# A change to a kernel

A Trainium2 kernel in raw Bass. Each change is traced through the code before it is run; then its result is given, and at the end why.

## The inputs

From the reference program:

~~~python
D_MODEL = 2048
BATCH = 1
SEQ = 256
DEPTH = 1
MLA_HEADS = 8
MLA_Q_RANK = 768
MLA_KV_RANK = 512
MLA_NOPE = 128
MLA_ROPE = 64
MLA_V = 128
ROPE_THETA = 10000.0
Q_BLOCK = 128
NSA_HEADS = 8
NSA_GROUPS = 2
NSA_HPG = NSA_HEADS // NSA_GROUPS
NSA_DK = 192
NSA_DV = 128
CMP_LEN = 32
CMP_STRIDE = 16
CMP_HIDDEN = 256
SLC_LEN = 64
SLC_TOPN = 16
WINDOW = 512
N_BRANCH = 3
NSA_Q_BLOCK = 64
REL_BUCKETS = 32
REL_MAX_DIST = 128
D_FF = 5632
EPS = 1e-6
MIX_WIDTH = MLA_HEADS * MLA_V + NSA_HEADS * NSA_DV
IN_SPLITS = (
    MLA_Q_RANK,
    MLA_KV_RANK,
    MLA_ROPE,
    NSA_HEADS * NSA_DK,
    N_BRANCH * NSA_GROUPS * NSA_DK,
    N_BRANCH * NSA_GROUPS * NSA_DV,
    NSA_HEADS * N_BRANCH,
)
D_IN = sum(IN_SPLITS)
kernel_name = 'hybrid_mla_nsa_macaron_adaln'
_drawn_inputs = setup_inputs
def setup_inputs(seed: int = 0) -> dict:
    key = jax.random.key(seed)
    keys = iter(jax.random.split(key, 40))
    L, D = DEPTH, D_MODEL
    def nrm(shape, s=1.0):
        return jax.random.normal(next(keys), shape, jnp.float32) * s
    def w(shape, fan_in, s=1.0):
        return nrm(shape, s * fan_in ** -0.5)
    def gain(shape):
        return 1.0 + nrm(shape, 0.02)
    return {
        'x': nrm((BATCH, SEQ, D)),
        'c': nrm((BATCH, D)),
        'w_ada': w((L, D, 9 * D), D, 0.5),
        'b_ada': nrm((L, 9 * D), 0.02),
        'norm_ffn1': gain((L, D)),
        'w1_gate': w((L, D, D_FF), D),
        'w1_up': w((L, D, D_FF), D),
        'w1_down': w((L, D_FF, D), D_FF),
        'norm_mix': gain((L, D)),
        'w_in': w((L, D, D_IN), D),
        'mla_q_norm': gain((L, MLA_Q_RANK)),
        'w_uq': w((L, MLA_Q_RANK, MLA_HEADS * (MLA_NOPE + MLA_ROPE)), MLA_Q_RANK),
        'mla_kv_norm': gain((L, MLA_KV_RANK)),
        'w_ukv': w((L, MLA_KV_RANK, MLA_HEADS * (MLA_NOPE + MLA_V)), MLA_KV_RANK),
        'pe_cmp_k': nrm((L, CMP_LEN, NSA_DK), 0.1),
        'w_cmp_k1': w((L, CMP_LEN * NSA_DK, CMP_HIDDEN), CMP_LEN * NSA_DK),
        'w_cmp_k2': w((L, CMP_HIDDEN, NSA_DK), CMP_HIDDEN),
        'pe_cmp_v': nrm((L, CMP_LEN, NSA_DV), 0.1),
        'w_cmp_v1': w((L, CMP_LEN * NSA_DV, CMP_HIDDEN), CMP_LEN * NSA_DV),
        'w_cmp_v2': w((L, CMP_HIDDEN, NSA_DV), CMP_HIDDEN),
        'rel_bias': nrm((REL_BUCKETS, NSA_HEADS), 0.1),
        'w_out': w((L, MIX_WIDTH, D), MIX_WIDTH),
        'norm_ffn2': gain((L, D)),
        'w2_gate': w((L, D, D_FF), D),
        'w2_up': w((L, D, D_FF), D),
        'w2_down': w((L, D_FF, D), D_FF),
        'norm_final': gain((D,)),
    }
def setup_inputs(seed=0):
    import zlib
    import numpy as np
    out = dict(_drawn_inputs(seed))
    spreads = {}
    factors = {'b_ada': 3.779,
     'norm_ffn1': 8.0,
     'norm_mix': 8.0,
     'mla_q_norm': 8.0,
     'mla_kv_norm': 8.0,
     'pe_cmp_k': 8.0,
     'w_cmp_k1': 3.644,
     'w_cmp_k2': 3.633,
     'pe_cmp_v': 40.092,
     'rel_bias': 24.502,
     'norm_ffn2': 23.001,
     'norm_final': 8.504}
    for name, (base, spread) in spreads.items():
        noise = np.random.default_rng([zlib.crc32(name.encode()), seed]).standard_normal(out[name].shape)
        drawn = base * np.exp(spread * noise) if base else spread * noise
        out[name] = __import__('jax').numpy.asarray(drawn.astype(out[name].dtype))
    for name, factor in factors.items():
        out[name] = (out[name] * factor).astype(out[name].dtype)
    return out
~~~

## The kernel

This version passes the check below. Parts that the changes do not touch are left out, as marked.

~~~python
from contextlib import ExitStack
import numpy as np
import concourse.bass as bass
from concourse import mybir
P = 128
F32 = mybir.dt.float32
F32R = mybir.dt.float32r
ALU = mybir.AluOpType
ACT = mybir.ActivationFunctionType
AX = mybir.AxisListType
D, SEQ, FF = 2048, 256, 5632
TT = SEQ // P
KD = D // P
KF = FF // P
CW = 512
Q_RANK, KV_RANK, ROPE, NOPE, VD = 768, 512, 64, 128, 128
HEADS = 8
DK = NOPE + ROPE
GROUPS, HPG = 2, 4
CMP_LEN, CMP_STRIDE, CMP_HID = 32, 16, 256
N_CMP = (SEQ - CMP_LEN) // CMP_STRIDE + 1
BUCKETS, MAX_DIST = 32, 128
EPS = 1e-6
SCALE = float(DK) ** -0.5
MASKED = -1e30
CMP_IN_REACH = [min(N_CMP, ((t + 1) * P - CMP_LEN) // CMP_STRIDE + 1) for t in range(TT)]
C_Q, C_KV, C_KR = 0, Q_RANK, Q_RANK + KV_RANK
C_NQ = C_KR + ROPE
C_NK = C_NQ + HEADS * DK
C_NV = C_NK + 3 * GROUPS * DK
C_NG = C_NV + 3 * GROUPS * VD
D_IN = C_NG + HEADS * 3
LAST_W = D_IN - (D_IN // CW) * CW
RING = 4
ADA_CHUNKS = 9 * D // CW
START_CHUNKS = 8
START_STEPS = 9
HALF = KD // 2
HALVES = 2 * START_CHUNKS
CMP_PANELS = 24
STAGES = {"gu0": (FF // CW, KD), "dn0": (D // CW, KF // 2), "win": (D_IN // CW + 1, KD // 2),
          "uq": (HEADS * DK // CW, Q_RANK // P // 2), "ukv": (HEADS * 2 * P // CW, KV_RANK // P // 2),
          "wout": (D // CW, KD // 2), "gu1": (FF // CW, KD), "dn1": (D // CW, KF // 2)}
def slot_of(stage, j, last):
    if stage in ("uq", "ukv"):
        return min(range(RING), key=lambda s: last[s])
    panels = STAGES[stage][1]
    whole = panels // RING * RING
    if panels == whole:
        return j % RING
    return j % RING if j < whole - RING else (j - whole + RING) % (RING - 1)
def count_panels():
    table, uses, last, n = {}, [0] * RING, [None] * RING, 0
    for stage, (units, panels) in STAGES.items():
        for u in range(units):
            for j in range(panels):
                s = slot_of(stage, j, last)
                uses[s] += 1
                table[stage, u, j] = (n, uses[s], last[s], s)
                last[s] = n
# ... lines 61 to 67 stand in the diff
             + [("win", u, [0]) for u in (1, 3, 5, 7)] + [("late", 0, [1]), ("late", 1, [0])]
             + [("gu1", u, [0]) for u in range(1, 5)])
    q = START_CHUNKS
    for stage, u, accs in where:
        of[stage, u] = [(q + e, a) for e, a in enumerate(accs)]
        q += len(accs)
    assert q == ADA_CHUNKS
    before, steps, uses, last, step = {}, {}, [0, 0], [None, None], 0
    for (stage, _), chunks in of.items():
        for q, a in chunks:
            if stage in ("start", "dn0"):
                before[q] = (uses[a], last[a], None if last[a] is None else steps[last[a]] + 1)
            else:
                before[q] = (uses[a], q - 1, step - KD + 1)
            uses[a] += 1
            last[a] = q
            steps[q] = step
            step += START_STEPS if stage == "start" else KD
    steps[ADA_CHUNKS] = step
    return of, before, steps
PANELS = count_panels()
ADA_OF, ADA_BEFORE, ADA_STEPS = count_chunks()
LATE = ADA_OF["late", 0][0][0]
class Unit:
    def __init__(self, stage, first, i=None, step=1, times=1):
        self.stage, self.first, self.i, self.step, self.times = stage, first, i, step, times
    def at(self, f):
        v = [f(self.first + r * self.step) for r in range(self.times)]
        if self.i is None or self.times == 1:
            return v[0]
        by = v[1] - v[0]
        assert all(b - a == by for a, b in zip(v, v[1:])), (self.stage, v)
        return self.i * by + v[0]
    def done(self, j):
        return self.at(lambda u: PANELS[self.stage, u, j][0] + 1)
    def slot(self, j):
        return PANELS[self.stage, self.first, j][3]
    def landed(self, j):
        return self.at(lambda u: 16 * PANELS[self.stage, u, j][1])
    def slot_free(self, j):
        if PANELS[self.stage, self.first, j][2] is None:
            return None
        return self.at(lambda u: PANELS[self.stage, u, j][2] + 1)
def units(eng, stage, first, last, step=1):
    times = (last - first) // step
    assert times * step == last - first
    with eng.Fori(0, times) as i:
        for e in range(step):
            yield Unit(stage, first + e, i, step, times)
def before(U):
    return Unit(U.stage, U.first - 1, U.i, U.step, U.times)
def part(U, ring, s):
    if U.stage == "win" and U.first == STAGES["win"][0] - 1:
        return ring[:, s, :].rearrange("p (k n) -> p k n", k=2)[:, :, 0:LAST_W]
    return ring[:, s, :]
def bucket_table():
    dist = SEQ - 1 - np.arange(384)
    n = np.maximum(dist, 0)
    exact = BUCKETS // 2
    nf = np.maximum(n, 1).astype(np.float32)
    large = exact + (np.log(nf / np.float32(exact)) / np.float32(np.log(MAX_DIST / exact))
                     * np.float32(BUCKETS - exact)).astype(np.int32)
    bucket = np.where(n < exact, n, np.minimum(large, BUCKETS - 1))
    table = np.zeros((BUCKETS + 1, 384), np.float32)
    table[bucket, np.arange(384)] = 1.0
    table[:, dist < 0] = 0.0
    table[BUCKETS, dist < 0] = MASKED
    return table
def rope_table():
    inv = np.float32(10000.0) ** (-np.arange(0, ROPE, 2, dtype=np.float32) / np.float32(ROPE))
    ang = np.arange(SEQ, dtype=np.float32)[:, None] * inv[None, :]
    both = np.stack([np.cos(ang), np.sin(ang)], 1).astype(np.float32)
    return np.ascontiguousarray(both.reshape(TT, P, 2, ROPE // 2).transpose(1, 0, 2, 3))
def decoder_layer(nc, x, c, w_ada, b_ada, norm_ffn1, w1_gate, w1_up, w1_down, norm_mix, w_in,
                  mla_q_norm, w_uq, mla_kv_norm, w_ukv, pe_cmp_k, w_cmp_k1, w_cmp_k2, pe_cmp_v,
                  w_cmp_v1, w_cmp_v2, rel_bias, w_out, norm_ffn2, w2_gate, w2_up, w2_down,
                  norm_final, out):
# ... lines 145 to 157 left out
    with ExitStack() as ctx:
# ... lines 159 to 170 left out
        VROWS = {"ffn1": 0, "mix": 16, "ffn2": 32, "q": 48, "kv": 54, "c": 58}
# ... lines 172 to 260 left out
        acc_turned, mod_done = sem("acc_turned"), sem("mod_done")
# ... lines 262 to 270 left out
        nrm = {n: {m: sem(f"{m}_{n}") for m in to_rstd + to_T} for n in ("ffn1", "mix", "ffn2", "mla")}
# ... lines 272 to 286 left out
        NORM_OF = {"gu0": "ffn1", "win": "mix", "gu1": "ffn2", "wout": "o"}
        ada_after = {"gu0": 4, "dn0": 4, "win": 0, "gu1": 4}
        NBANKS = {"ffn1": 1, "mix": 3, "ffn2": 2, "mla": 2, "o": 3}
# ... lines 290 to 292 left out
        SHIFT_OF = {"ffn1": 0, "mix": 3, "ffn2": 6}
        RSTD_USE = {"ffn1": 1, "mix": 2, "ffn2": 3}
# ... lines 295 to 300 left out
        def ada_use(q, p):
            return 2 * (q - START_CHUNKS) + p // RING + 1 + (CMP_PANELS // RING if q >= LATE else 0)
# ... lines 303 to 316 left out
        def _(sp):
# ... lines 318 to 369 left out
            for q in range(START_CHUNKS // 2):
# ... lines 371 to 438 left out
        def _(pool):
# ... lines 440 to 462 left out
            for r in range(KD // 2):
                round_lo("ffn1", r, (hT_hi, hT_lo), 2 * r)
# ... lines 465 to 478 left out
            pool.wait_ge(mod_done, LATE)
# ... lines 480 to 491 left out
        def _(pe):
# ... lines 493 to 511 left out
            def turn_ada(U, e):
# ... lines 513 to 515 left out
                if not (U.stage == "start" and U.first == 0):
                    pe.wait_ge(mod_done, q)
# ... lines 518 to 520 left out
            def start_half(i):
                q = i // 2
                if i == 0:
                    pe.wait_ge(silu_c_done, 2)
                if i % 2 == 0 and q >= 2:
                    pe.wait_ge(acc_step, START_STEPS * (q - 1))
                pe.wait_ge(half_landed[i % RING], 16 * (i // RING + 1))
                for kk in range(HALF):
                    k, g = i % 2 * HALF + kk, kk % 4
                    mm = pe.matmul(ps[32 * g:32 * g + 32, ROW_BANK[q % 2], :], silu_pad[:, k, :],
                                   ada_half[:, i % RING, kk * CW:(kk + 1) * CW], start=k < 4, stop=k >= KD - 4)
                mm.then_inc(half_used, 1)
            def turn_norm(n, r, src):
                nb = NBANKS[n]
                if r >= nb:
                    pe.wait_ge(nrm[n]["T_lo_done" if n == "o" else "tmp_done"], r - nb + 1)
                if n == "o" and r < HEADS // 2:
                    pe.wait_ge(A["o_done"], 2 * (NSA + 2 * r + 2))
                elif n == "o":
                    pe.wait_ge(A["cmp_o"], 2 * r + 2)
                for kk in range(2):
                    for t in range(TT):
                        dst = ps[:, T_BANK + r % nb, (kk * TT + t) * P:(kk * TT + t + 1) * P]
                        mm = pe.transpose(dst, src(2 * r + kk, t), ident[:, :])
                mm.then_inc(nrm[n]["turned"], 1)
            def x_tile(k, t):
                return x_sb[:, t, k * P:(k + 1) * P]
            def spread_rstd(n, bank):
                pe.wait_ge(nrm[n]["xn_done"], 1)
                for t in range(TT):
                    mm = pe.matmul(ps[:, bank, t * P:(t + 1) * P], ones[:, :], diag_r[:, t, :], start=True, stop=True)
                mm.then_inc(rstd_mm, 1)
            def rounds_ahead(n, r, src=x_tile):
                ahead = r + NBANKS[n] - 1
                if r >= 1 and ahead < KD // 2:
                    turn_norm(n, ahead, src)
            def turn_products(f, U):
                pe.wait_ge(gu[f]["prod_done"], U.at(lambda u: 2 * u + 2))
                for b in range(2):
                    for kk in range(2):
                        for t in range(TT):
                            mm = pe.transpose(ps[:, T_BANK + b, (kk * TT + t) * P:(kk * TT + t + 1) * P],
                                              act_sg[:, t, (2 * b + kk) * P:(2 * b + kk + 1) * P], ident[:, :])
                    mm.then_inc(gu[f]["prod_turned"], 1)
            def gate_up_unit(f, U, fresh):
                prev = None if U.first == 0 else before(U)
                for j in range(KD):
                    if fresh:
                        r = j // 2
                        if j % 2 == 0:
                            rounds_ahead(NORM_OF[U.stage], r)
                            pe.wait_ge(nrm[NORM_OF[U.stage]]["T_lo_done"], r + 1)
                    elif j == 0:
                        pe.wait_ge(gu[f]["silu_done"], U.at(lambda u: 2 * u))
                    elif j == 1:
                        pe.wait_ge(gu[f]["prod_done"], U.at(lambda u: 2 * u))
                    panel(U, j, (hT_hi, hT_lo), j // 2 * 2, 2 * (j % 2), j < 2, j >= KD - 2)
                    if j == 13 and (U.stage, U.first) in ADA_OF:
                        turn_ada(U, 0)
                    if not fresh and j == 1:
                        turn_products(f, prev)
            def gate_broadcast(f, c):
                pe.wait_ge(gat[f]["diag_done"], c + 1)
                if c > 0:
                    pe.wait_ge(gat[f]["gate_b_done"], c)
                pe.matmul(ps[:, MISC_BANK, :], ones[:, :], norm_tmp[:, c % 2, :], start=True, stop=True).then_inc(gat[f]["gate_mm"], 1)
            def down_unit(f, U):
                stage, L = U.stage, STAGES[U.stage][1]
                done = res[stage]["bank_read"]
                for j in range(L):
                    if j == L - 2 and U.first == 0:
                        pe.wait_ge(gu[f]["actT_lo_done"], 2 * (FF // CW))
                    def tile_ready(t):
                        if j == 0 and U.first > 0:
                            pe.wait_ge(done, U.at(lambda u: 2 * (u - 1) + t + 1))
                        elif j == 0:
                            pe.wait_ge(gu[f]["silu_done"], 2 * (FF // CW))
                    panel(U, j, (act_hi, act_lo), 2 * j, 0, j == 0, j == L - 1, tile_ready=tile_ready)
                    if j == 20 and f == 0:
                        turn_ada(U, 1)
                    if j == 1 and U.first == 0:
                        turn_products(f, Unit(f"gu{f}", FF // CW - 1))
                    if j == 14 and f == 0:
                        turn_ada(U, 0)
                    if U.first == 0 and j in (8, 10, 12, 14):
                        gate_broadcast(2 * f, (j - 8) // 2)
            pe.wait_ge(const_landed, 16 * 10)
            pe.transpose(ps[:, MISC_BANK, 0:NV], v_rows[:, :], ident[0:NV, 0:NV]).then_inc(v_turned, 1)
            def turn_start(q):
                turn_ada(Unit("start", q), 0)
            def first_panel(j):
                if j % 2 == 0:
                    pe.wait_ge(nrm["ffn1"]["T_lo_done"], j // 2 + 1)
                panel(Unit("gu0", 0), j, (hT_hi, hT_lo), j // 2 * 2, 2 * (j % 2), j < 2, j >= KD - 2)
            start_half(0)
            start_half(1)
            pe.wait_ge(rel_rep_set, 1)
            for h in range(HEADS + 1):
                if h >= 4:
                    pe.wait_ge(rev_done, h - 3)
                pe.matmul(ps[:, h % 4, 0:384], rel_rep[:, h, :], bucket_sb[:, :], start=True, stop=True)\
# ... lines 622 to 647 stand in the diff
            def first_rounds(n, src, added=None):
                for r in range(NBANKS[n]):
                    if added is not None:
                        pe.wait_ge(added, 2 * (r // 2) + 2)
                    turn_norm(n, r, src)
                    if r == 0 and n in RSTD_USE:
                        spread_rstd(n, MISC_BANK)
            for U in units(pe, "gu0", 1, FF // CW):
                gate_up_unit(0, U, False)
            down_unit(0, Unit("dn0", 0))
            for U in units(pe, "dn0", 1, D // CW):
                down_unit(0, U)
            def project_in(U, width=CW):
                L = STAGES["win"][1]
                for j in range(L):
                    def tile_ready(t):
                        if j == 0 and U.first > 0:
                            pe.wait_ge(copied["win"], U.at(lambda u: 2 * (u - 1) + t + 1))
                        elif j == 0:
                            pe.wait_ge(res["dn0"]["bank_read"], 2 * (D // CW))
                    if U.first == 0:
                        rounds_ahead("mix", j)
                        pe.wait_ge(nrm["mix"]["T_lo_done"], j + 1)
                    panel(U, j, (hT_hi, hT_lo), 2 * j, 0, j == 0, j == L - 1, width, tile_ready)
                    if j == 0 and U.first > 0 and U.first % 2 == 0:
                        turn_ada(before(U), 0)
            pe.wait_ge(mod_done, ADA_OF["win", 1][0][0])
            first_rounds("mix", x_tile, res["dn0"]["x_added"])
            project_in(Unit("win", 0))
            for U in units(pe, "win", 1, STAGES["win"][0] - 1, 2):
                project_in(U)
            def turn_keys(r):
                for i in range(2):
                    for t in range(TT):
                        k0 = C_NK + (2 * r + i) * DK
                        cols = slice(i * SEQ + t * P, i * SEQ + (t + 1) * P)
                        pe.transpose(ps[:, KEY_BANK[r], cols], proj[:, t, k0:k0 + P], ident[:, :])
                        mm = pe.transpose(ps[0:ROPE, KEY_BANK[r] + 1, cols], proj[:, t, k0 + P:k0 + DK], ident[:, :])
                mm.then_inc(A["k_turned"], 1)
            id32 = ident[0:CMP_LEN, 0:CMP_LEN]
            pe.transpose(ps[:, MISC_BANK, 0:32], pe_sb[:, 0:P], id32)
            pe.transpose(ps[0:ROPE, MISC_BANK, 32:64], pe_sb[:, P:DK], id32)
            pe.transpose(ps[:, MISC_BANK, 64:96], pe_sb[:, DK:DK + VD], id32).then_inc(A["pe_turned"], 1)
            pe.wait_ge(copied["win"], 2 * ((C_NV - 1) // CW + 1))
            pe.wait_ge(nrm["mix"]["tmp_done"], KD // 2)
            turn_keys(0)
            turn_keys(1)
            project_in(Unit("win", STAGES["win"][0] - 1), LAST_W)
            pe.wait_ge(A["kT_copied"], 2)
            pe.wait_ge(A["kT64_copied"], 2)
            turn_keys(2)
            pe.wait_ge(copied["win"], 2 * ((C_NV + GROUPS * VD - 1) // CW + 1))
            for g in range(GROUPS):
                for t in range(TT):
                    mm = pe.transpose(ps[:, 2, g * SEQ + t * P:g * SEQ + (t + 1) * P],
                                      proj[:, t, C_NV + g * VD:C_NV + (g + 1) * VD], ident[:, :])
            mm.then_inc(A["v_turned_c"], 1)
            pe.wait_ge(mod_done, LATE)
            pe.wait_ge(A["cmp_pads_set"], 3)
            for m in range(CMP_PANELS):
                which, l0 = m // 8, m % 8 * 4
                if m % 8 == 0:
                    pe.wait_ge(A["kpe_done"], (4, 8, 12)[which])
                pe.wait_ge(ada_landed[m % RING], 16 * (2 * (LATE - START_CHUNKS) + m // RING + 1))
                blocks, rows = ((kpe128, P), (kpe64, ROPE), (vpe, P))[which]
                for l in range(4):
                    mm = pe.matmul(ps[32 * l:32 * l + 32, 6 + which // 2, 0:CMP_HID], blocks[:, l0 + l, :],
                                   ada_raw[0:rows, m % RING, l * CMP_HID:(l + 1) * CMP_HID],
                                   start=m in (0, 16), stop=m in (15, 23))
                mm.then_inc(A["cw_used"], 1)
                if m % 3 == 2 and m >= 8 and m < 23:
                    r = (m - 8) // 3
                    if r == 0:
                        pe.wait_ge(A["kT_copied"], 3)
                        pe.wait_ge(A["kT64_copied"], 3)
                        pe.wait_ge(nrm["mla"]["xn_done"], 4)
                    c0 = C_Q if r < 3 else C_KV - 6 * P
                    turn_norm("mla", r, lambda k, t: proj[:, t, c0 + k * P:c0 + (k + 1) * P])
# ... lines 726 to 836 left out
            def turn_p(u):
# ... lines 838 to 840 left out
                elif u == 0:
                    pe.wait_ge(mod_done, LATE + 1)
# ... lines 843 to 886 left out
                if 0 <= s - 2 < last:
                    turn_p(s - 2)
                if s == last + 1:
                    cmp_times_v(0)
                if 0 <= s - 3 < last:
                    times_v(s - 3)
            def o_tile(k, t):
                return (o_mla if k < HEADS else o_nsa)[:, t, k % HEADS * VD:(k % HEADS + 1) * VD]
            def project_out(U):
                L = STAGES["wout"][1]
                for j in range(L):
                    def tile_ready(t):
                        if j == 0 and U.first > 0:
                            pe.wait_ge(res["wout"]["bank_read"], U.at(lambda u: 2 * (u - 1) + t + 1))
                        elif j == 0:
                            pe.wait_ge(A["o_done"], 2 * last)
                    if U.first == 0:
                        rounds_ahead("o", j, o_tile)
                        pe.wait_ge(nrm["o"]["T_lo_done"], j + 1)
                        if 2 <= j <= 5:
                            gate_broadcast(1, j - 2)
                    panel(U, j, (hT_hi, hT_lo), 2 * j, 0, j == 0, j == L - 1, CW, tile_ready)
                    if U.first == 0 and j == 0:
                        cmp_times_v(1)
                    if U.first == 0 and j == 6:
                        turn_ada(Unit("late", 1), 0)
            pe.wait_ge(A["pT_copied"], last)
            first_rounds("o", o_tile)
            project_out(Unit("wout", 0))
            for U in units(pe, "wout", 1, STAGES["wout"][0]):
                project_out(U)
            first_rounds("ffn2", x_tile, res["wout"]["x_added"])
            pe.wait_ge(res["wout"]["bank_read"], 2 * (D // CW))
            gate_up_unit(1, Unit("gu1", 0), True)
            for a, b in ((1, 5), (5, FF // CW)):
                for U in units(pe, "gu1", a, b):
                    gate_up_unit(1, U, False)
            down_unit(1, Unit("dn1", 0))
            for U in units(pe, "dn1", 1, D // CW):
                down_unit(1, U)
        @block.scalar
        def _(act):
            def hi(U, j):
                s = U.slot(j)
                act.wait_ge(raw_landed[s], U.landed(j))
                free = U.slot_free(j)
                if free is not None:
                    act.wait_ge(mm_done, free)
                act.activation(part(U, w_hi, s), part(U, raw, s), ACT.Copy).then_inc(hi_done, 1)
            def silu(f, U):
                act.wait_ge(mm_done, U.done(KD - 2))
                for t in range(TT):
                    act.activation(act_sg[:, t, :], ps[:, t, :], ACT.Silu).then_inc(gu[f]["silu_done"], 1)
            def actT(f, U):
                for b in range(2):
                    act.wait_ge(gu[f]["prod_turned"], U.at(lambda u: 2 * u + b + 1))
                    at = U.at(lambda u: (4 * u + 2 * b) * SEQ)
                    act.activation(act_hi[:, :, :].rearrange("p k n -> p (k n)")[:, bass.ds(at, CW)],
                                   ps[:, T_BANK + b, :], ACT.Copy).then_inc(gu[f]["actT_hi_done"], 1)
            def load_root_table():
                act.activation(stat[:, 5, 3:4], ones[:, 0:1], ACT.Sqrt)
            def root(n, w):
                act.wait_ge(nrm[n]["mean"], 1)
                act.activation(stat[:, 2, 0:w], stat[:, 1, 0:w], ACT.Sqrt).then_inc(nrm[n]["root"], 1)
            def x_squares(n, added, U):
                c0 = U.at(lambda u: u * CW)
                for t in range(TT):
                    if added is not None:
                        act.wait_ge(added, U.at(lambda u: 2 * u + t + 1))
                    act.activation(norm_tmp[:, t, :], x_sb[:, t, bass.ds(c0, CW)], ACT.Square,
                                   accum_out=x_sq[:, t, bass.ds(U.at(lambda u: u), 1)]).then_inc(nrm[n]["squares"], 1)
                act.wait_ge(nrm[n]["squares"], U.at(lambda u: 2 * u + 2))
            def round_hi(n, r, T, k):
                if n == "o":
                    act.wait_ge(nrm[n]["turned"], r + 1)
                    src = ps[:, T_BANK + r % NBANKS[n], :]
                else:
# ... lines 964 to 969 stand in the diff
                    ins.then_inc(shifted, 1)
                    act.wait_ge(shifted, r + 1)
                if n in ("mix", "ffn2"):
                    for kk in range(2):
                        ins = act.activation(T[:, k + kk, :], src[:, kk * SEQ:(kk + 1) * SEQ], ACT.Identity,
                                             bias=shift_col(n, k + kk))
                else:
                    ins = act.activation(T[:, k:k + 2, :].rearrange("p k n -> p (k n)"), src, ACT.Copy)
                ins.then_inc(nrm[n]["T_hi_done"], 1)
            def copy_rstd(n, bank):
                act.wait_ge(rstd_mm, RSTD_USE[n])
                act.activation(rstd_b[:, :], ps[:, bank, 0:SEQ], ACT.Copy).then_inc(rstd_b_done, 1)
            def gate_copy(f, c, dst, factor):
                act.wait_ge(gat[f]["gate_mm"], c + 1)
                act.activation(dst[:, c * CW:(c + 1) * CW], ps[:, MISC_BANK, :], ACT.Copy, scale=factor)\
                   .then_inc(gat[f]["gate_b_done"], 1)
            def copy_out(stage, U, dst, bank, width=CW):
                at = U.at(lambda u: u * CW)
                for t in range(TT):
                    wait_products(act, U, t)
                    act.activation(dst[:, t, bass.ds(at, width)], ps[:, bank + t, 0:width], ACT.Copy)\
                       .then_inc(copied[stage], 1)
            dma = act.dma_start
            dma(ident[:, :], ident_c).then_inc(const_landed, 16)
            for name, v in (("ffn1", norm_ffn1), ("mix", norm_mix), ("ffn2", norm_ffn2), ("q", mla_q_norm),
                            ("kv", mla_kv_norm), ("c", c)):
                n = v.shape[1] // P
                dma(v_rows[VROWS[name]:VROWS[name] + n, :], v[0].rearrange("(k p) -> k p", p=P))\
                    .then_inc(const_landed, 16)
            dma(bucket_sb[:, :], bucket_c).then_inc(const_landed, 16)
            dma(pe_sb[:, 0:DK], pe_cmp_k[0]).then_inc(const_landed, 16)
            dma(pe_sb[:, DK:DK + VD], pe_cmp_v[0]).then_inc(const_landed, 16)
            act.wait_ge(rel_set, 2)
            dma(rel_sb[0:BUCKETS, 0:HEADS], rel_bias).then_inc(rel_landed, 16)
            dma(x_sb[:, :, :], x_t).then_inc(x_landed, 16)
            act.wait_ge(v_done, 1)
            act.activation(silu_c[:, :], v_cols[:, VROWS["c"]:NV], ACT.Silu).then_inc(silu_c_done, 1)
            act.wait_ge(silu_pad_set, 1)
            act.activation(silu_pad[:, :, 0], v_cols[:, VROWS["c"]:NV], ACT.Silu).then_inc(silu_c_done, 1)
            def fresh_unit(n, U, per, added, last_chunk):
                hi(U, 0)
                hi(U, 1)
                load_root_table()
                x_squares(n, added, last_chunk)
                root(n, TT)
                copy_rstd(n, MISC_BANK)
                round_hi(n, 0, hT_hi, 0)
                round_hi(n, 1, hT_hi, 2)
                for j in range(2, STAGES[U.stage][1]):
                    hi(U, j)
                    if j % per == 0 and j // per >= 2:
                        round_hi(n, j // per, hT_hi, j // per * 2)
            def gate_up_unit(f, U):
                for j in range(KD):
                    hi(U, j)
                    if j == 1:
                        silu(f, before(U))
                    if j == 3:
                        actT(f, before(U))
            def down_unit(f, U):
                for j in range(STAGES[U.stage][1]):
                    hi(U, j)
                    if U.first == 0:
                        if j == 1:
                            silu(f, Unit(f"gu{f}", FF // CW - 1))
                        if j == 3:
                            actT(f, Unit(f"gu{f}", FF // CW - 1))
                        if j in (10, 12, 14, 16):
                            gate_copy(2 * f, (j - 10) // 2, gate_b, 0.5)
                    elif j == 3:
                        x_squares(("mix", "final")[f], res[U.stage]["x_added"], before(U))
            act.wait_ge(ones_set, 1)
            load_root_table()
            act.wait_ge(x_landed, 16)
            for u in range(D // CW):
                x_squares("ffn1", None, Unit("dn0", u))
            for h in range(HEADS + 1):
                act.wait_ge(rev_mm, h + 1)
                act.activation(rev_b[:, h, :], ps[:, h % 4, 0:384], ACT.Copy, scale=1.0 / SCALE).then_inc(rev_done, 1)
            root("ffn1", TT)
            copy_rstd("ffn1", T_BANK)
            for j in range(0, KD, 4):
                hi(Unit("gu0", 0), j)
                round_hi("ffn1", j // 2, hT_hi, j)
                hi(Unit("gu0", 0), j + 1)
                round_hi("ffn1", j // 2 + 1, hT_hi, j + 2)
# ... lines 1056 to 1177 left out
        def _(dve):
# ... lines 1179 to 1205 left out
            def add_start(q):
                a = q % 2
                dve.wait_ge(half_used, 2 * q + 2)
                dve.wait_ge(b_landed[a], 16 * (ADA_BEFORE[q][0] + 1))
                if ADA_BEFORE[q][1] is not None:
                    dve.wait_ge(acc_turned, ADA_BEFORE[q][1] + 1)
                dve.tensor_tensor(acc[:, a, :], ps[:, ROW_BANK[a], :], b_row[:, a, :], ALU.add)\
                   .then_inc(acc_step, START_STEPS)
            def sum_ada(U, e):
# ... lines 1215 to 1217 left out
                dve.tensor_reduce(mod_cols[:, bass.ds(col * 4, 4)],
                                  ps[:, ADA_BANK, :].rearrange("p (b n) -> p b n", b=4), AX.X, ALU.add)\
                   .then_inc(mod_done, 1)
# ... lines 1221 to 1238 left out
                for t in range(TT):
                    ins = dve.tensor_scalar(diag_r[:, t, :], ident[:, :], stat[:, 5, t:t + 1], None, ALU.mult)
                ins.then_inc(nrm[n]["xn_done"], 1)
            def make_scale(n, seg, mods):
                dve.wait_ge(mod_done, mods)
                g0 = VROWS[n]
                then_wait(dve.scalar_tensor_tensor(scale_cols[:, :], mod_cols[:, seg * KD:(seg + 1) * KD], 1.0,
                                                   v_cols[:, g0:g0 + KD], ALU.add, ALU.mult))
            def round_tmp(n, r):
                dve.wait_ge(nrm[n]["turned"], r + 1)
                if r >= 2:
                    dve.wait_ge(nrm[n]["T_lo_done"], r - 1)
                if r == 0 and n in RSTD_USE:
                    dve.wait_ge(rstd_b_done, RSTD_USE[n])
                for kk in range(2):
                    k = 2 * r + kk
                    dst, src = (a[:, kk * SEQ:(kk + 1) * SEQ]
                                for a in (norm_tmp[:, r % 2, :], ps[:, T_BANK + r % NBANKS[n], :]))
                    if n == "mla":
                        ins = dve.tensor_scalar(dst, src, v_cols[:, VROWS["q"] + k:VROWS["q"] + k + 1], None, ALU.mult)
                    else:
                        ins = dve.scalar_tensor_tensor(dst, src, scale_cols[:, k:k + 1], rstd_b[:, :], ALU.mult, ALU.mult)
                ins.then_inc(nrm[n]["tmp_done"], 1)
            def round_lo(n, r):
                dve.wait_ge(nrm[n]["T_hi_done"], r + 1)
                for kk in range(2):
                    k = 2 * r + kk
                    ins = dve.scalar_tensor_tensor(hT_lo[:, k, :], norm_tmp[:, r % 2, kk * SEQ:(kk + 1) * SEQ],
                                                   shift_col(n, k), hT_hi[:, k, :].bitcast(F32), ALU.add, ALU.subtract)
                ins.then_inc(nrm[n]["T_lo_done"], 1)
            def o_lo(r):
                dve.wait_ge(nrm["o"]["T_hi_done"], r + 1)
                dve.tensor_tensor(hT_lo[:, 2 * r:2 * r + 2, :].rearrange("p k n -> p (k n)"),
                                  ps[:, T_BANK + r % NBANKS["o"], :],
                                  hT_hi[:, 2 * r:2 * r + 2, :].rearrange("p k n -> p (k n)").bitcast(F32), ALU.subtract)\
                   .then_inc(nrm["o"]["T_lo_done"], 1)
            def product(f, U):
                dve.wait_ge(mm_done, U.done(KD - 1))
                for t in range(TT):
                    dve.wait_ge(gu[f]["silu_done"], U.at(lambda u: 2 * u + t + 1))
                    dve.tensor_tensor(act_sg[:, t, :], act_sg[:, t, :], ps[:, 2 + t, :], ALU.mult)\
                       .then_inc(gu[f]["prod_done"], 1)
            def actT_low(f, U):
                flat = [a[:, :, :].rearrange("p k n -> p (k n)") for a in (act_hi, act_lo)]
                for b in range(2):
                    dve.wait_ge(gu[f]["actT_hi_done"], U.at(lambda u: 2 * u + b + 1))
                    at = U.at(lambda u: (4 * u + 2 * b) * SEQ)
                    dve.tensor_tensor(flat[1][:, bass.ds(at, CW)], ps[:, T_BANK + b, :],
                                      flat[0][:, bass.ds(at, CW)].bitcast(F32), ALU.subtract)\
                       .then_inc(gu[f]["actT_lo_done"], 1)
            def residual(U, gate):
                s = res[U.stage]
                at = U.at(lambda u: u * CW)
                for t in range(TT):
                    wait_products(dve, U, t)
                    dve.tensor_tensor(act_sg[:, t, :], ps[:, t, :], gate[:, bass.ds(at, CW)], ALU.mult)\
                       .then_inc(s["bank_read"], 1)
                    dve.wait_ge(s["bank_read"], U.at(lambda u: 2 * u + t + 1))
                    xs = x_sb[:, t, bass.ds(at, CW)]
                    dve.tensor_tensor(xs, xs, act_sg[:, t, :], ALU.add).then_inc(s["x_added"], 1)
                dve.wait_ge(s["x_added"], U.at(lambda u: 2 * u + 2))
            def gate_diag(f, c, seg):
                if c >= 2:
                    dve.wait_ge(gat[f]["gate_mm"], c - 1)
                for b in range(4):
                    col = seg * KD + 4 * c + b
                    ins = dve.tensor_scalar(norm_tmp[:, c % 2, b * P:(b + 1) * P], ident[:, :],
                                            mod_cols[:, col:col + 1], None, ALU.mult)
                ins.then_inc(gat[f]["diag_done"], 1)
            dve.memset(rel_sb[:, :], 0.0).then_inc(rel_set, 1)
            dve.wait_ge(rel_set, 1)
            dve.memset(rel_sb[BUCKETS:BUCKETS + 1, :], 1.0).then_inc(rel_set, 1)
            dve.wait_ge(v_turned, 1)
            dve.tensor_copy(v_cols[:, :], ps[:, MISC_BANK, 0:NV]).then_inc(v_done, 1)
            dve.wait_ge(silu_c_done, 1)
            def sum_start(q):
                sum_ada(Unit("start", q), 0)
# ... lines 1316 to 1322 stand in the diff
            def first_lo(*panels):
# ... lines 1324 to 1341 stand in the diff
                prev()
                norm_x(n)
                lo(U, 0)
                for r in range(2):
                    round_tmp(n, r)
                round_lo(n, 0)
                lo(U, 1)
                round_lo(n, 1)
                for j in range(2, STAGES[U.stage][1]):
                    if j % per == 0 and j // per >= 2:
                        round_tmp(n, j // per)
                    lo(U, j)
                    if j % per == 0 and j // per >= 2:
                        round_lo(n, j // per)
                    if U.stage == "gu0":
                        ada_between(U, j)
            def ada_between(U, j):
                if (U.stage, U.first) not in ADA_OF:
                    return
                p = j - ada_after[U.stage]
                if 0 <= p < 8 * len(ADA_OF[U.stage, U.first]):
                    add_ada(U, p // 8, p % 8)
                if U.stage in ("gu0", "gu1") and j == KD - 1:
                    sum_ada(U, 0)
                if U.stage == "dn0" and j in (17, 21):
                    sum_ada(U, int(j == 21))
            def gate_up_unit(f, U):
                for j in range(KD):
                    lo(U, j)
                    if j == 1:
                        product(f, before(U))
                    if j == 3:
                        actT_low(f, before(U))
                    ada_between(U, j)
            def down_unit(f, U):
                L = STAGES[U.stage][1]
                for j in range(L):
                    lo(U, j)
                    if j == 1:
                        if U.first == 0:
                            product(f, Unit(f"gu{f}", FF // CW - 1))
                        else:
                            residual(before(U), gate_b)
                    if j == 3:
                        if U.first == 0:
                            actT_low(f, Unit(f"gu{f}", FF // CW - 1))
                    if U.first == 0 and j in (6, 8, 10, 12):
                        gate_diag(2 * f, (j - 6) // 2, 2 + 6 * f)
                    ada_between(U, j)
            for U in units(dve, "gu0", 1, 6):
                gate_up_unit(0, U)
            dve.wait_ge(rev_stored, 16)
            for U in units(dve, "gu0", 6, FF // CW):
                gate_up_unit(0, U)
            down_unit(0, Unit("dn0", 0))
            for U in units(dve, "dn0", 1, D // CW):
                down_unit(0, U)
            fresh_unit(Unit("win", 0), "mix", 4, 20, 1,
                       lambda: residual(Unit("dn0", D // CW - 1), gate_b))
            for U in units(dve, "win", 1, STAGES["win"][0] - 1, 2):
                for j in range(8):
                    lo(U, j)
                    ada_between(U, j)
                    if j == 3 and U.first % 2 == 0:
                        sum_ada(before(U), 0)
            U = Unit("win", STAGES["win"][0] - 1)
            for j in range(8):
                lo(U, j)
            def copy_rope_keys(r):
                dve.wait_ge(A["k_turned"], r + 1)
                dve.tensor_copy(kT64[0:ROPE, 2 * r:2 * r + 2, :].rearrange("p k n -> p (k n)"), ps[0:ROPE, KEY_BANK[r] + 1, :])\
                   .then_inc(A["kT64_copied"], 1)
            def add_position(i, rows, dst, src):
                for g in range(GROUPS):
                    for a in range(2):
                        ls = slice(16 * a, 16 * a + 16)
                        blocks = src(g)[:, 16 * a:16 * a + 16 * N_CMP].rearrange("p (n b) -> p b n", b=16)
# ... lines 1419 to 1620 left out
~~~

## The check

Each version is built for the chip and then run in the instruction-level simulator with its race detector on. The run must end, and the outputs must be finite and agree with the reference within bounds. A version can fail by a data race, a semaphore race, a deadlock, NaN or inf, wrong values, a read of memory that it has not written, or a refusal by the build. The simulator fills memory that was never written with NaN and refuses most reads of bytes that still belong to an earlier tile. The race detector takes semaphore waits and drains, with what follows from them, as order. Queue order serves between TensorE's matmuls and transposes, except in the row-tile case below; on another engine it does not order a compute instruction's write after an earlier compute instruction's read, whatever the distance. It also counts as data races, when nothing orders them, two engines on one PSUM bank and 32-partition quadrant, reads included; two matmuls from different row tiles of one tiling mode into one bank and quadrant; and two Pool instructions in which different Q7 cores both read or both write the same 16 partitions, the cores being counted from each operand's start partition. A wait on an engine's compute instruction covers its earlier compute instructions. Most reads of SBUF or PSUM bytes last written under another tensor's name are refused, padding included.

## Change 1, to the kernel above

~~~diff
--- before.py
+++ after.py
@@ -61,7 +61,7 @@
                 n += 1
     return table
 def ada_column(q):
-    return q % 2 * (START_CHUNKS // 2) + q // 2 if q < START_CHUNKS else q
+    return (1 - q % 2) * (START_CHUNKS // 2) + q // 2 if q < START_CHUNKS else q
 def count_chunks():
     of = {("start", u): [(u, u % 2)] for u in range(START_CHUNKS)}
     where = ([("gu0", u, [0]) for u in range(1, STAGES["gu0"][0])] + [("dn0", u, [0, 1]) for u in range(4)]
@@ -622,26 +622,27 @@
                     .then_inc(rev_mm, 1)
             start_half(2)
             turn_start(0)
-            start_half(3)
             pe.wait_ge(ones_set, 1)
             pe.wait_ge(rev_done, HEADS + 1)
             spread_rstd("ffn1", T_BANK)
             pe.wait_ge(rstd_b_done, 1)
+            turn_norm("ffn1", 0, x_tile)
+            start_half(3)
             for i in range(START_CHUNKS // 2):
                 more = 4 * i + 4 < HALVES
-                turn_norm("ffn1", 2 * i, x_tile)
                 turn_start(2 * i + 1)
+                turn_norm("ffn1", 2 * i + 1, x_tile)
+                first_panel(4 * i)
                 if more:
                     start_half(4 * i + 4)
-                turn_norm("ffn1", 2 * i + 1, x_tile)
+                first_panel(4 * i + 1)
                 if more:
                     start_half(4 * i + 5)
-                first_panel(4 * i)
-                first_panel(4 * i + 1)
+                first_panel(4 * i + 2)
                 if more:
+                    turn_start(2 * i + 2)
+                    turn_norm("ffn1", 2 * i + 2, x_tile)
                     start_half(4 * i + 6)
-                    turn_start(2 * i + 2)
-                first_panel(4 * i + 2)
                 first_panel(4 * i + 3)
                 if more:
                     start_half(4 * i + 7)
@@ -964,6 +965,7 @@
                     act.wait_ge(nrm[n]["tmp_done"], r + 1)
                     src = norm_tmp[:, r % 2, :]
                 if n == "ffn1":
+                    act.wait_ge(mod_done, r // 2 * 2 + 2)
                     for kk in range(2):
                         at = src[:, kk * SEQ:(kk + 1) * SEQ]
                         ins = act.activation(at, at, ACT.Identity, bias=shift_col(n, k + kk))
@@ -1316,7 +1318,7 @@
             def first_features(i):
                 cols = slice(4 * i, 4 * i + 4)
                 g0 = VROWS["ffn1"]
-                dve.wait_ge(mod_done, 2 * i + 2)
+                dve.wait_ge(mod_done, 2 * i + 1)
                 then_wait(dve.scalar_tensor_tensor(scale_cols[:, cols], mod_cols[:, KD + 4 * i:KD + 4 * i + 4], 1.0,
                                                    v_cols[:, g0 + 4 * i:g0 + 4 * i + 4], ALU.add, ALU.mult))
                 round_tmp("ffn1", 2 * i)
@@ -1324,18 +1326,19 @@
                 for j in panels:
                     lo(Unit("gu0", 0), j)
             add_start(0)
-            add_start(1)
             sum_start(0)
             norm_x("ffn1")
+            first_features(0)
+            add_start(1)
             for i in range(START_CHUNKS // 2):
                 sum_start(2 * i + 1)
-                first_features(i)
                 first_lo(4 * i)
                 round_tmp("ffn1", 2 * i + 1)
                 first_lo(4 * i + 1, 4 * i + 2, 4 * i + 3)
                 if i + 1 < START_CHUNKS // 2:
                     add_start(2 * i + 2)
                     sum_start(2 * i + 2)
+                    first_features(i + 1)
                     add_start(2 * i + 3)
             def fresh_unit(U, n, scale, mods, per, prev):
                 make_scale(n, scale, mods)
~~~

### Trace

1. Hunks in order.
- `ada_column`: even start chunks map to 4 + q//2, odd ones to q//2.
- PE prologue and loop: `turn_norm("ffn1", 0)` moves up and `start_half(3)` follows it. Loop order changes over T_BANK, ADA_BANK, ROW_BANK and panel banks 0-3.
- ACT `round_hi`: new wait on `mod_done`.
- DVE `first_features`: wait becomes 2i+1.
- DVE prologue and loop: `first_features` moves ahead of the odd chunk, and `add_start(1)` moves behind it.

2. Columns. START_CHUNKS = 8 and KD = 16. `mod_cols[:, bass.ds(col * 4, 4)]` is written per chunk. Chunk 0 gives column 4, elements 16..19; chunk 2 gives 20..23; chunk 6 gives 28..31. `first_features(i)` reads `mod_cols[:, KD + 4 * i:KD + 4 * i + 4]`: 16..19, 20..23, 28..31. Chunk 2i supplies these, and `mod_done` 2i+1 counts chunks 0..2i. Chunk 1 gives 0..3 and chunk 7 gives 12..15, the shifts. Chunks from 8 up keep their column. The lines using `ada_column` are left out.

3. Is each shift ready at its reader? ACT reads `shift_col(n, k + kk)` for k = 2r. Rounds 0 and 1 need elements 0..3 from chunk 1, and the wait is 2. Rounds 2 and 3 wait for 4; round 7 uses 12..15 from chunk 7 and waits for 8. This closes the read-after-write. Pool's `round_lo` body is left out; its T_hi progress would follow ACT's wait.

4. Does the prologue cycle? PE runs halves 0 and 1, nine rel matmuls, half 2, then `turn_start(0)`. DVE `add_start(0)` needs `half_used` 2 and steps `acc_step` by 9. `sum_start(0)` makes `mod_done` 1, and `norm_x` feeds `spread_rstd`. ACT copies T_BANK, and only after `rstd_b_done` 1 does PE run `turn_norm(0)`. `first_features(0)` needs `mod_done` 1, `turned` 1 and `rstd_b_done` 1, all available. PE then issues half 3, giving `half_used` 4, and `add_start(1)` follows.

5. Trip i = 0. `turn_start(1)` waits `mod_done` 1; the rest of its wait is unseen, but `add_start(1)` is reachable. `turn_norm(1)` waits `tmp_done` 1, made before `add_start(1)`. `first_panel(0)` needs `T_lo_done` 1, hence `round_hi(0)` and `mod_done` 2 from `sum_start(1)`, which needs only the earlier `turn_start(1)`. DVE then does lo(0), round_tmp(1) with `turned` 2, and lo(1..3). Half 4 waits `acc_step` 9 and half 5 has no acc wait. Panels 1 and 2 pass with `T_lo_done` 1 and 2. `add_start(2)` needs `half_used` 6, reached before panel 2. PE then passes `turn_start(2)`, and `turn_norm(2)` with `tmp_done` 2. Half 6 waits `acc_step` 18 from `add_start(1)`.

6. Trip i = 1. `first_features(1)` needs `mod_done` 3, `turned` 3 and, in `round_tmp(2)`, `T_lo_done` 1. None needs chunk 3. `add_start(3)` needs `half_used` 8, issued after panel 3. Panel 4 needs `round_hi(2)` with `mod_done` 4 from `sum_start(3)`, which `turn_start(3)` permits. ACT hi(4) needs `mm_done` at most 1, already reached. No cycle.

7. Last trip. In i = 2 PE does `turn_start(6)`, `turn_norm(6)` and halves 14, 15. In i = 3 `turn_start(7)` meets `add_start(7)`, `turn_norm(7)` meets `tmp_done` 7, and `round_hi(7)` meets `mod_done` 8. Every half 0..15, turn 0..7 and panel 0..15 appears once.

8. Could a bank or a row be overtaken? T_BANK: round r+1 is written after `tmp_done` r+1, DVE's read of round r. ROW_BANK: chunk q starts after `acc_step` 9(q-1), the read of chunk q-2. ADA_BANK: chunk q is turned after `mod_done` q. `acc` slot a: `ADA_BEFORE[q][1] + 1` waits for chunk q-2's turn. `norm_tmp`: `round_tmp(r)` waits `T_lo_done` r-1. The Trainium skill's PSUM page says two engines must be kept apart by bank and quadrant; these waits do it if the bank constants, left out, are distinct as before. `start_half` pieces of one chunk still run k < 4 first, so `first_mm` is not repeated on a column group.

9. SP's load order is left out. Half j+4 needs slot use j+1; half 7 now needs half 3, which depends on no weight panel. Half 8 needs half 4, now behind panel 0. A stall would follow if SP held panel 0's load behind half 8, against DVE's order, which converts panels 0..3 before `add_start(2)`. This cannot be settled from the lines but looks unlikely.

10. Weighing. No fault is certain. The riskiest new access is ACT's shift bias read, closed by `act.wait_ge(mod_done, r // 2 * 2 + 2)`. The remaining doubt is SP's unseen order. The forecast is a pass.

Verdict before the run: it passes the check (chance of passing: 88 in 100).

### Result

The version passed the check. It also gave the right result on a Trainium2 chip.

## Why change 1 passed

A near version deadlocked:

~~~text
DeadlockException: Deadlock detected!
simulate(): machine quiescent with 55 timeline(s) still parked — deadlock:
  core 0 I-1738: parked on SemWait { wait: SyncWait { sync_type: semaphore, id: 147, ant_name: Some("T_hi_done_ffn1"), wait_mode: sem_ge_imm, wait_value: Some(1), wait_reg: None }, receive_overhead_ns: 35 }
  core 0 I-1882: parked on SemWait { wait: SyncWait { sync_type: semaphore, id: 144, ant_name: Some("xn_done_ffn1"), wait_mode: sem_ge_imm, wait_value: Some(1), wait_reg: None }, receive_overhead_ns: 29 }
[cut]
~~~

From that version to this one:

~~~diff
--- before.py
+++ after.py
@@ -1327,8 +1327,8 @@
                     lo(Unit("gu0", 0), j)
             add_start(0)
-            add_start(1)
             sum_start(0)
             norm_x("ffn1")
             first_features(0)
+            add_start(1)
             for i in range(START_CHUNKS // 2):
                 sum_start(2 * i + 1)
~~~

The tightest place is the DVE prologue. After the change PE issues `start_half(3)` only behind `spread_rstd("ffn1", T_BANK)`, the wait on `rstd_b_done` and `turn_norm("ffn1", 0, x_tile)`. `add_start(1)` waits `half_used` for 2 * 1 + 2 = 4, so it needs half 3. The placement of `add_start(1)` behind `norm_x("ffn1")` and `first_features(0)` keeps this free of a cycle. DVE needs only `half_used` 2 for `add_start(0)`, then raises `xn_done`; PE spreads rstd, turns round 0 and issues half 3.

The near version has `add_start(1)` before `sum_start(0)` and `norm_x`. There DVE waits for `half_used` 4 while PE waits in `spread_rstd` for `xn_done`, which DVE has not reached. The message shows a wait on `xn_done_ffn1` for 1, likely this PE wait. The wait on `T_hi_done_ffn1` for 1 is likely a downstream consumer, since ACT's first round never starts. The DVE wait itself is not in the printed part. The cycle is read from the printed code: each engine's stream holds at an unmet wait, and each of these two waits needs an instruction that stands behind the other.

The shift read is kept right by `act.wait_ge(mod_done, r // 2 * 2 + 2)`, since chunk 1 now carries elements 0 to 3.

The trace in hindsight. The forecast was right. Step 4 decided it: `norm_x` feeds `spread_rstd` before half 3, and `add_start(1)` with `half_used` 4 comes after. It did not say that the old placement would close a cycle. Steps 5 to 7 recount correctly. Step 3 is false in "round 7 uses 12..15": with k = 2r round 7 reads elements 14 and 15, and round 6 reads 12 and 13; chunk 7 supplies all four, so the wait for 8 still holds.

Beside step 9: PE's own wait on `half_landed` is `16 * (i // RING + 1)`, so there half 4 needs use 2 of slot 0, and half 7 needs use 2 of slot 3. Step 9's doubt about SP's load order rested on left-out lines, and the pass settles it for this version. Step 8 assumed the left-out bank constants, step 3 left Pool's body open, and step 5 the rest of `turn_ada`'s waits; the check and the chip run raised nothing there.

To carry over. When an instruction on one engine is moved behind a wait for another engine, check that the other engine's stream does not wait for that instruction's increment before it produces what the first wait needs. Here that means comparing where half 3 is issued with where `add_start(1)` and `norm_x` stand.
